# Start-up ordering of the hybrid decode/prefill step: a handshake for the vector engine's clears, initial `x_rows` copies moved to the gpsimd queue, and vector drains regrouped around waits

A Trainium2 kernel in raw Bass, reviewed for correctness before it was run.

## The reference

~~~python
import math
import jax, jax.numpy as jnp
from jax import lax
import numpy as np
D_MODEL = 1024
BATCH = 1
SEQ = 512
DEPTH = 2
DEC_BATCH = 8
DEC_SEQ = 1
PAST_LEN = 512
PAGE_SIZE = 128
D_MIX = D_MODEL
ATTN_WIDTH = D_MIX // 2
CONV_CH = D_MIX - ATTN_WIDTH
HEAD_DIM = 64
N_HEADS = ATTN_WIDTH // (2 * HEAD_DIM)
N_SUB = 2 * N_HEADS
V_DIM = 2 * HEAD_DIM
ROT_DIM = HEAD_DIM // 4
ROPE_THETA = 500000.0
CONV_W = 31
CONV_BUF = CONV_W - 1
N_GROUPS = 4
EXP_PER_GROUP = 4
N_EXPERTS = N_GROUPS * EXP_PER_GROUP
TOP_K = 2
D_EXPERT = D_MODEL // 2
Q_BLOCK = 128
EPS = 1e-6
D_IN = 3 * ATTN_WIDTH + 2 * CONV_CH
kernel_name = 'hymba_diffattn_conformer_hiermoe_step'
def rmsnorm(x, g):
    xf = x.astype(jnp.float32)
    y = xf * lax.rsqrt(jnp.mean(xf * xf, axis=-1, keepdims=True) + EPS)
    return (y * g.astype(jnp.float32)).astype(x.dtype)
def layernorm(x, g, b):
    xf = x.astype(jnp.float32)
    mu = jnp.mean(xf, axis=-1, keepdims=True)
    xc = xf - mu
    y = xc * lax.rsqrt(jnp.mean(xc * xc, axis=-1, keepdims=True) + EPS)
    return (y * g.astype(jnp.float32) + b.astype(jnp.float32)).astype(x.dtype)
def rope_partial(x, pos):
    inv = jnp.power(ROPE_THETA, -jnp.arange(0, ROT_DIM, 2, dtype=jnp.float32) / ROT_DIM)
    ang = pos.astype(jnp.float32)[:, None] * inv[None, :]
    cos = jnp.cos(ang)[None, :, None, :]
    sin = jnp.sin(ang)[None, :, None, :]
    xr = x[..., :ROT_DIM].astype(jnp.float32)
    x1, x2 = xr[..., :ROT_DIM // 2], xr[..., ROT_DIM // 2:]
    rot = jnp.concatenate([x1 * cos - x2 * sin, x2 * cos + x1 * sin], axis=-1)
    return jnp.concatenate([rot.astype(x.dtype), x[..., ROT_DIM:]], axis=-1)
def project(h, w_in, q_g, k_g, pos):
    B, T, _ = h.shape
    z = h @ w_in
    q, k, v, a, gt = jnp.split(z, [ATTN_WIDTH, 2 * ATTN_WIDTH, 3 * ATTN_WIDTH, 3 * ATTN_WIDTH + CONV_CH], axis=-1)
    q = rope_partial(rmsnorm(q.reshape(B, T, N_SUB, HEAD_DIM), q_g), pos)
    k = rope_partial(rmsnorm(k.reshape(B, T, N_SUB, HEAD_DIM), k_g), pos)
    v = v.reshape(B, T, N_HEADS, V_DIM)
    u = a * jax.nn.sigmoid(gt)
    return q, k, v, u
def diff_lambda(lq1, lk1, lq2, lk2, lam_init):
    f = jnp.float32
    return (jnp.exp(jnp.sum(lq1.astype(f) * lk1.astype(f))) -
            jnp.exp(jnp.sum(lq2.astype(f) * lk2.astype(f))) + lam_init)
def diff_attend(q, k, v, q_pos, k_pos, lam):
    s = jnp.einsum('bqhd,bkhd->bhqk', q, k, preferred_element_type=jnp.float32) * (HEAD_DIM ** -0.5)
    s = jnp.where(k_pos[None, :] <= q_pos[:, None], s, -jnp.inf)
    p = jax.nn.softmax(s, axis=-1)
    B, _, Tq, Tk = p.shape
    p = p.reshape(B, N_HEADS, 2, Tq, Tk)
    a = (p[:, :, 0] - lam * p[:, :, 1]).astype(v.dtype)
    return jnp.einsum('bhqk,bkhe->bqhe', a, v)
def prompt_attention(q, k, v, lam):
    B, S = q.shape[0], q.shape[1]
    nb = S // Q_BLOCK
    qb = q.reshape(B, nb, Q_BLOCK, N_SUB, HEAD_DIM).transpose(1, 0, 2, 3, 4)
    k_pos = jnp.arange(S, dtype=jnp.int32)
    def blk(args):
        qi, i = args
        q_pos = i * Q_BLOCK + jnp.arange(Q_BLOCK, dtype=jnp.int32)
        return diff_attend(qi, k, v, q_pos, k_pos, lam)
    o = lax.map(blk, (qb, jnp.arange(nb, dtype=jnp.int32)))
    return o.transpose(1, 0, 2, 3, 4).reshape(B, S, N_HEADS, V_DIM)
def diff_finish(o, sub_g, lam_init):
    B, T = o.shape[0], o.shape[1]
    return (rmsnorm(o, sub_g) * (1.0 - lam_init)).reshape(B, T, ATTN_WIDTH)
def conv_branch(u_ext, w, b, ln_g, ln_b):
    y = lax.conv_general_dilated(u_ext, w[:, None, :], window_strides=(1,), padding='VALID',
                                 dimension_numbers=('NWC', 'WIO', 'NWC'),
                                 feature_group_count=CONV_CH) + b
    return jax.nn.silu(layernorm(y, ln_g, ln_b))
def hier_moe(h, w_rg, w_re, w_gate, w_up, w_down):
    B, T, D = h.shape
    x = h.reshape(B * T, D)
    gp = jax.nn.softmax((x @ w_rg).astype(jnp.float32), axis=-1)
    g_idx = jnp.argmax(gp, axis=-1)
    g_w = jnp.max(gp, axis=-1)
    el = (x @ w_re).astype(jnp.float32).reshape(-1, N_GROUPS, EXP_PER_GROUP)
    el = jnp.take_along_axis(el, g_idx[:, None, None], axis=1)[:, 0]
    tv, ti = lax.top_k(el, TOP_K)
    tw = jax.nn.softmax(tv, axis=-1) * g_w[:, None]
    eidx = g_idx[:, None] * EXP_PER_GROUP + ti
    gates = jnp.sum(jax.nn.one_hot(eidx, N_EXPERTS, dtype=jnp.float32) * tw[..., None], axis=1)
    hg = jnp.einsum('nd,edf->nef', x, w_gate)
    hu = jnp.einsum('nd,edf->nef', x, w_up)
    act = jax.nn.silu(hg) * hu * gates[..., None].astype(x.dtype)
    y = jnp.einsum('nef,efd->nd', act, w_down)
    return y.reshape(B, T, D)
def setup_inputs(seed: int = 0) -> dict:
    key = jax.random.key(seed)
    ks = jax.random.split(key, 32)
    f = jnp.float32
    n_pages = PAST_LEN // PAGE_SIZE
    n_phys = (DEC_BATCH * n_pages * 5) // 4
    nrm = lambda k, shape, s: jax.random.normal(k, shape, f) * s
    perm = jax.random.permutation(ks[5], n_phys)[:DEC_BATCH * n_pages]
    return {
        'x_prompt': nrm(ks[0], (BATCH, SEQ, D_MODEL), 1.0),
        'x_sample': nrm(ks[1], (DEC_BATCH, DEC_SEQ, D_MODEL), 1.0),
        'cache_k': nrm(ks[2], (DEPTH, n_phys, PAGE_SIZE, N_SUB, HEAD_DIM), 1.0),
        'cache_v': nrm(ks[3], (DEPTH, n_phys, PAGE_SIZE, N_HEADS, V_DIM), 1.0),
        'state_conv': nrm(ks[4], (DEPTH, DEC_BATCH, CONV_BUF, CONV_CH), 0.5),
        'page_table': perm.reshape(DEC_BATCH, n_pages).astype(jnp.int32),
        'norm1_g': 1.0 + nrm(ks[6], (DEPTH, D_MODEL), 0.02),
        'w_in': nrm(ks[7], (DEPTH, D_MODEL, D_IN), D_MODEL ** -0.5),
        'q_norm_g': 1.0 + nrm(ks[8], (DEPTH, HEAD_DIM), 0.02),
        'k_norm_g': 1.0 + nrm(ks[9], (DEPTH, HEAD_DIM), 0.02),
        'lam_q1': nrm(ks[10], (DEPTH, HEAD_DIM), 0.1),
        'lam_k1': nrm(ks[11], (DEPTH, HEAD_DIM), 0.1),
        'lam_q2': nrm(ks[12], (DEPTH, HEAD_DIM), 0.1),
        'lam_k2': nrm(ks[13], (DEPTH, HEAD_DIM), 0.1),
        'subln_g': 1.0 + nrm(ks[14], (DEPTH, V_DIM), 0.02),
        'conv_w': nrm(ks[15], (DEPTH, CONV_W, CONV_CH), CONV_W ** -0.5),
        'conv_b': nrm(ks[16], (DEPTH, CONV_CH), 0.02),
        'conv_ln_g': 1.0 + nrm(ks[17], (DEPTH, CONV_CH), 0.02),
        'conv_ln_b': nrm(ks[18], (DEPTH, CONV_CH), 0.02),
        'w_out': nrm(ks[19], (DEPTH, D_MIX, D_MODEL), D_MIX ** -0.5),
        'norm2_g': 1.0 + nrm(ks[20], (DEPTH, D_MODEL), 0.02),
        'w_router_group': nrm(ks[21], (DEPTH, D_MODEL, N_GROUPS), D_MODEL ** -0.5),
        'w_router_expert': nrm(ks[22], (DEPTH, D_MODEL, N_EXPERTS), D_MODEL ** -0.5),
        'w_gate': nrm(ks[23], (DEPTH, N_EXPERTS, D_MODEL, D_EXPERT), D_MODEL ** -0.5),
        'w_up': nrm(ks[24], (DEPTH, N_EXPERTS, D_MODEL, D_EXPERT), D_MODEL ** -0.5),
        'w_down': nrm(ks[25], (DEPTH, N_EXPERTS, D_EXPERT, D_MODEL), D_EXPERT ** -0.5),
    }
def reference(x_prompt, x_sample, cache_k, cache_v, state_conv, page_table,
              norm1_g, w_in, q_norm_g, k_norm_g, lam_q1, lam_k1, lam_q2, lam_k2, subln_g,
              conv_w, conv_b, conv_ln_g, conv_ln_b, w_out, norm2_g,
              w_router_group, w_router_expert, w_gate, w_up, w_down):
    B, S, D = x_prompt.shape
    DB, T = x_sample.shape[0], x_sample.shape[1]
    past = page_table.shape[1] * cache_k.shape[2]
    pos_p = jnp.arange(S, dtype=jnp.int32)
    pos_s = past + jnp.arange(T, dtype=jnp.int32)
    kpos_s = jnp.arange(past + T, dtype=jnp.int32)
    xp, xs = x_prompt, x_sample
    kp_l, vp_l, cp_l, ks_l, vs_l, cs_l = [], [], [], [], [], []
    for l in range(DEPTH):
        lam_init = 0.8 - 0.6 * math.exp(-0.3 * l)
        lam = diff_lambda(lam_q1[l], lam_k1[l], lam_q2[l], lam_k2[l], lam_init)
        h = rmsnorm(xp, norm1_g[l])
        q, k, v, u = project(h, w_in[l], q_norm_g[l], k_norm_g[l], pos_p)
        att = diff_finish(prompt_attention(q, k, v, lam), subln_g[l], lam_init)
        u_ext = jnp.pad(u, ((0, 0), (CONV_BUF, 0), (0, 0)))
        cnv = conv_branch(u_ext, conv_w[l], conv_b[l], conv_ln_g[l], conv_ln_b[l])
        xp = xp + jnp.concatenate([att, cnv], axis=-1) @ w_out[l]
        xp = xp + hier_moe(rmsnorm(xp, norm2_g[l]), w_router_group[l], w_router_expert[l],
                           w_gate[l], w_up[l], w_down[l])
        kp_l.append(k); vp_l.append(v); cp_l.append(u_ext[:, -CONV_BUF:])
        h = rmsnorm(xs, norm1_g[l])
        q, k, v, u = project(h, w_in[l], q_norm_g[l], k_norm_g[l], pos_s)
        k_past = cache_k[l, page_table].reshape(DB, past, N_SUB, HEAD_DIM)
        v_past = cache_v[l, page_table].reshape(DB, past, N_HEADS, V_DIM)
        k_all = jnp.concatenate([k_past, k], axis=1)
        v_all = jnp.concatenate([v_past, v], axis=1)
        att = diff_finish(diff_attend(q, k_all, v_all, pos_s, kpos_s, lam), subln_g[l], lam_init)
        u_ext = jnp.concatenate([state_conv[l], u], axis=1)
        cnv = conv_branch(u_ext, conv_w[l], conv_b[l], conv_ln_g[l], conv_ln_b[l])
        xs = xs + jnp.concatenate([att, cnv], axis=-1) @ w_out[l]
        xs = xs + hier_moe(rmsnorm(xs, norm2_g[l]), w_router_group[l], w_router_expert[l],
                           w_gate[l], w_up[l], w_down[l])
        ks_l.append(k); vs_l.append(v); cs_l.append(u_ext[:, -CONV_BUF:])
    return (xp, xs, jnp.stack(kp_l), jnp.stack(vp_l), jnp.stack(cp_l),
            jnp.stack(ks_l), jnp.stack(vs_l), jnp.stack(cs_l))
_drawn_inputs = setup_inputs
def setup_inputs(seed=0):
    import zlib
    import numpy as np
    out = dict(_drawn_inputs(seed))
    spreads = {}
    factors = {'subln_g': 15.433,
     'conv_ln_g': 7.567,
     'conv_ln_b': 16.23,
     'q_norm_g': 4.775,
     'lam_q1': 2.728,
     'lam_k1': 3.981,
     'norm2_g': 7.205}
    for name, (base, spread) in spreads.items():
        noise = np.random.default_rng([zlib.crc32(name.encode()), seed]).standard_normal(out[name].shape)
        drawn = base * np.exp(spread * noise) if base else spread * noise
        out[name] = __import__('jax').numpy.asarray(drawn.astype(out[name].dtype))
    for name, factor in factors.items():
        out[name] = (out[name] * factor).astype(out[name].dtype)
    return out
~~~

## The kernel before

This version failed with a data race:

~~~text
RaceCondition: Single-core race (core 0)
WRITE(ss) without proper synchronization with prior op WRITE(ss) which is DVE instruction #2, but this WRITE is only synchronized with DVE instructions through #0.
Prior Instruction I-3553 : DVE Memset out=[dt.float32@ss_set:[[16, 128], [1, 16]]] mode=Const constant=1065353216 
Current Instruction I-2657 : ACT Activation wait:S[x_in]>=R[Activation_tmp_2654] out=[dt.float32@feat_set:[[4160, 128], [520, 2], [1, 512]], dt.float32@ss_set:[[16, 128], [1, 1]]] in=[dt.float32@x_set:[[5120, 128], [1, 1024]], 0, 1, 0] func=ActivationFunctionType.Square 
~~~

Parts that the change does not touch are left out, as marked.

~~~python
import math
from contextlib import ExitStack
import numpy as np
import concourse.bass as bass
from concourse import mybir
ALU = mybir.AluOpType
ACT = mybir.ActivationFunctionType
AX = mybir.AxisListType.X
F32 = mybir.dt.float32
BF16 = mybir.dt.bfloat16
I32 = mybir.dt.int32
U32 = mybir.dt.uint32
P = 128
D = 1024
KC = D // P
SEQ, DEC = 512, 8
TOK = SEQ + DEC
TILES = SEQ // P + 1
SAMPLE = TILES - 1
DEPTH = 2
HEADS, SUBS, HD, VD = 4, 8, 64, 128
AW = 512
PAGES = 4
N_PHYS = 40
PAST = PAGES * P
TAPS = 31
BUF = TAPS - 1
CH = 4
GROUPS, EPG, EXPERTS = 4, 4, 16
F = 512
FC = F // P
EPS = 1e-6
SCALE = HD ** -0.5
ROT = 8
THETA = 500000.0
RSQRT_SEED = 0x5F3759DF
SLOTS = 6
SLOT_LOADS = 1 + EXPERTS // 2
MAX_SPILL = 8
SPILL_J = 4
PAY = 6
N_PARAM_DMAS = 22
BIG = 3.0e38
def const_layout():
    at, out = 0, {}
    for name, width in (("ident", P), ("before", P), ("ones", P), ("causal", P), ("iota", P),
                        ("cos", TILES * ROT), ("sin", TILES * ROT), ("own_seq", DEC * SUBS),
                        ("row_seq", DEC), ("pair", DEC * HEADS), ("even", 1), ("odd", 1), ("in_seq", 4),
                        ("pad_row", 1), ("valid", TILES), ("expert_of", EXPERTS * SPILL_J),
                        ("spill_j", EXPERTS * SPILL_J), ("spill_no", MAX_SPILL),
# ... lines 51 to 54 left out
def const_table():
# ... lines 56 to 66 left out
    put("iota", np.tile(p, (P, 1)))
# ... lines 68 to 79 left out
    put("row_seq", own.transpose(1, 2, 0).reshape(DEC * SUBS, DEC))
    pair = np.zeros((DEC, SUBS, DEC, HEADS))
    for i in b:
        for j in h:
            pair[i, j, i, j // 2] = 1
    put("pair", pair.reshape(DEC * SUBS, DEC * HEADS))
    put("even", np.tile([1, 0], DEC * HEADS)[:, None])
    put("odd", np.tile([0, 1], DEC * HEADS)[:, None])
    put("in_seq", np.kron(np.eye(4), np.ones((BUF, 1))))
    put("pad_row", TOK + p[:, None])
    valid = np.ones((P, TILES))
    valid[DEC:, SAMPLE] = 0
    put("valid", valid)
    put("expert_of", np.tile(np.repeat(np.arange(EXPERTS), SPILL_J), (P, 1)))
    put("spill_j", np.tile(P * np.tile(np.arange(1, SPILL_J + 1), EXPERTS), (P, 1)))
    put("spill_no", np.tile(np.arange(1, MAX_SPILL + 1), (P, 1)))
# ... lines 96 to 102 left out
def hybrid_step(nc, a, o, x_rows, xn_rows):
# ... lines 104 to 115 left out
    with ExitStack() as ctx:
        def sb(name, shape, dt=F32):
            return ctx.enter_context(nc.sbuf_tensor(name, shape, dt))
        def sem(name):
            return ctx.enter_context(nc.semaphore(name))
        x = sb("x", [P, TILES, D])
        feat = sb("feat", [P, KC, TOK])
        ring = sb("ring", [P, SLOTS, KC * AW])
        w_last = sb("w_last", [P, KC * AW])
        v_rows = sb("v_rows", [P, TILES, AW])
        qk_t = sb("qk_t", [P, 2, HEADS, AW])
        u_t = sb("u_t", [P, CH, BUF + SEQ])
        conv = sb("conv", [P, CH, TOK])
        probs = sb("probs", [P, 4, AW])
        const = sb("const", [P, const_width])
# ... lines 131 to 148 left out
        qk_new = qk_t[0:DEC, 0, 2, :]
        o_rows = u_t[:, 0, BUF:]
        o_sq = u_t[:, 1, BUF:]
        probs_flat = probs[:, :, :].rearrange("p s n -> p (s n)")
        s_dec = probs_flat[0:DEC * SUBS, 0:PAST + 1]
        p_dec = probs_flat[0:DEC * SUBS, 1024:1024 + PAST + 1]
        rs_conv = probs_flat[:, 0:TOK]
        qk_flat = qk_t[:, :, :, :].rearrange("p a h n -> p (a h n)")
        xe = qk_flat[:, 0:2 * D].rearrange("p (s n) -> p s n", s=2)
# ... lines 158 to 184 left out
        zs = sb("zs", [P, 2, 2])
        rz = sb("rz", [P, 2, HEADS])
        sn = sb("sn", [DEC, SUBS])
        sn_x = sb("sn_x", [DEC, DEC * SUBS])
        c_dec = u_t[0:DEC * SUBS, 2, BUF:BUF + 40]
        a_dec = u_t[:, 2, BUF + 128:BUF + 256].rearrange("p (g n) -> p g n", g=PAGES)
        a_new = u_t[0:DEC, 2, BUF + 256:BUF + 288]
        o_dec = u_t[:, 3, BUF:BUF + 96].rearrange("p (s n) -> p s n", s=3)
        pick = conv_flat[:, 0:480].rearrange("p (s n) -> p s n", s=6)
        slot_f = conv_flat[:, 1680:1824].rearrange("p (e c) -> p e c", c=3 + PAY)
        logit = conv_flat[:, 528:628].rearrange("p (t n) -> p t n", t=TILES)
        few = conv_flat[:, 628:708].rearrange("p (s t) -> p s t", t=TILES)
        key = conv_flat[:, 708:788].rearrange("p (t e) -> p t e", t=TILES)
        pay = conv_flat[:, 788:1028].bitcast(BF16).rearrange("p (t e c) -> p t e c", t=TILES, c=PAY)
        hot = conv_flat[:, 1040:1680].bitcast(BF16).rearrange("p (s t n) -> p s t n", s=2, n=P)
        gate = sb("gate", [P, EXPERTS + 1])
        rows_g = sb("rows_g", [P, EXPERTS + 1], U32)
        sp_f = sb("sp_f", [P, 3 * MAX_SPILL + 4])
        sp_i = sb("sp_i", [1, MAX_SPILL + 4], I32)
        cnt = sb("cnt", [P, EXPERTS])
        pt = sb("pt", [1, DEC * PAGES], I32)
        bank = [ctx.enter_context(nc.psum_tensor(f"bank{i}", [P, 512], F32)) for i in range(8)]
        start_in = sem("start_in")
        layer_go = sem("layer_go")
        slot_in = [sem(f"slot_in{s}") for s in range(SLOTS)]
        slot_used = [sem(f"slot_used{s}") for s in range(SLOTS)]
        last_in = sem("last_in")
        x_in = sem("x_in")
        x_again = sem("x_again")
        page_in = [sem(f"page_in{s}") for s in range(8)]
        k_used = sem("k_used")
        v_used = sem("v_used")
        params_in = sem("params_in")
        vec_ps = sem("vec_ps")
        vec_ok = sem("vec_ok")
        lam_sum = sem("lam_sum")
        lam_exp = sem("lam_exp")
        sq_ok = sem("sq_ok")
        rs_ok = sem("rs_ok")
        xn_ok = sem("xn_ok")
        turn_ps = sem("turn_ps")
# ... lines 226 to 303 left out
        y_ok = sem("y_ok")
        y_add = sem("y_add")
        sp_w = sem("sp_w")
        sp_hot = sem("sp_hot")
# ... lines 308 to 327 left out
        rows_of = [P] * SAMPLE + [DEC]
        items = [(qt, h) for qt in range(SAMPLE) for h in range(HEADS)]
        def cols(t):
            return slice(t * P, t * P + rows_of[t])
        block = ctx.enter_context(nc.Block())
        @block.sync
        def _(sp):
            def unit(weights, s, load, l):
                dst = ring[:, s, :].rearrange("p (c n) -> p c n", n=weights.shape[3])
                sp.wait_ge(slot_used[s], l * SLOT_LOADS + load + 1)
                sp.sem_inc(tick, 1)
                sp.dma_start(dst, weights.rearrange("a p c n -> p (a c) n"))\
                    .then_inc(slot_in[s], 16)
            for s in range(SLOTS):
                sp.sem_inc(slot_used[s], 1)
            sp.dma_start(const[:, :], a["const"]).then_inc(start_in, 16)
            sp.dma_start(pt[:, :], a["page_table"].rearrange("(a b) g -> a (b g)", a=1)).then_inc(start_in, 16)
            sp.dma_start(x_rows[0:SEQ, :], a["x_prompt"].rearrange("b s d -> (b s) d")).then_inc(start_in, 16)
            sp.dma_start(x_rows[SEQ:TOK, :], a["x_sample"].rearrange("b s d -> (b s) d")).then_inc(start_in, 16)
            sp.dma_start(x_rows[TOK:TOK + P, :], a["x_prompt"].rearrange("b s d -> (b s) d")[0:P, :])\
                .then_inc(start_in, 16)
            sp.wait_ge(start_in, 80)
            sp.sem_inc(layer_go, 1)
            with sp.Fori(0, DEPTH) as l:
                for s, u in enumerate((3, 4, 0, 1, 2)):
                    unit(w_in[bass.ds(l, 1), :, :, u * AW:(u + 1) * AW], s, 0, l)
                sp.wait_ge(layer_go, l + 1)
                sp.sem_inc(tick, 1)
                sp.dma_start(x[:, 0:4, :], x_rows[0:SEQ, :].rearrange("(t p) n -> p t n", p=P)).then_inc(x_in, 16)
                sp.dma_start(x[0:DEC, 4, :], x_rows[SEQ:TOK, :]).then_inc(x_in, 16)
                unit(w_out[bass.ds(l, 1), :, :, 0:AW], 5, 0, l)
                def page(cache, s, i):
                    n = sp.value_load(pt[0:1, bass.ds(i, 1)], min_val=0, max_val=N_PHYS - 1)
                    sp.dma_start(pages[:, s, :], cache[bass.ds(l * N_PHYS + n, 1)].rearrange("a p n -> p (a n)"))\
                        .then_inc(page_in[s], 16)
                sp.wait_ge(turn_ps, l * 10 + 10)
                sp.sem_inc(tick, 1)
                for j in range(8):
                    page(cache_k, j, j)
# ... lines 367 to 390 left out
                sp.sem_inc(tick, 1)
                sp.dma_start(x[:, 0:4, :], x_rows[0:SEQ, :].rearrange("(t p) n -> p t n", p=P)).then_inc(x_again, 16)
                sp.dma_start(x[0:DEC, 4, :], x_rows[SEQ:TOK, :]).then_inc(x_again, 16)
                with sp.Fori(0, EXPERTS // 2) as g:
                    for half in range(2):
# ... lines 396 to 406 left out
                        for j, w in enumerate((w_gate, w_up, w_down)):
                            sp.dma_start(ring[:, j, :].rearrange("p (c n) -> p c n", n=w.shape[3]),
                                         w[bass.ds(l * EXPERTS + e, 1)].rearrange("a p c n -> p (a c) n"))\
                                .then_inc(sp_w, 16)
                        sp.wait_ge(sp_dn, before + i + 1)
                        sp.sem_inc(tick, 1)
            sp.wait_ge(layer_go, DEPTH + 1)
            sp.dma_start(o["y_prompt"].rearrange("b s d -> (b s) d"), x_rows[0:SEQ, :]).then_inc(final_out, 16)
            sp.dma_start(o["y_sample"].rearrange("b s d -> (b s) d"), x_rows[SEQ:TOK, :]).then_inc(final_out, 16)
            sp.wait_ge(final_out, 32)
            sp.wait_ge(u_out, DEPTH * 48)
            sp.wait_ge(v_out, DEPTH * 80)
            sp.wait_ge(k_out, DEPTH * 80)
        @block.tensor
        def _(pe):
            def turn(dst, src, rows):
                return pe.transpose(dst, src, ident[0:rows, 0:rows])
            pe.wait_ge(start_in, 80)
            pe.sem_inc(v_used, 2)
            with pe.Fori(0, DEPTH) as l:
                pe.wait_ge(params_in, l * 16 * N_PARAM_DMAS + 16 * N_PARAM_DMAS)
                pe.sem_inc(pe_tick, 1)
                turn(bank[0][:, 0:29], vec_rows[0:29, :], 29)
                for c in range(CH):
                    mm = turn(bank[1][:, c * TAPS:(c + 1) * TAPS], conv_w_rows[:, c * P:(c + 1) * P], TAPS)
                mm.then_inc(vec_ps, 1)
                for t in range(TILES):
                    pe.wait_ge(xn_ok, l * TILES + t + 1)
                    for g in range(2):
                        b = 4 + 2 * (t % 2) + g
                        if t >= 2:
                            pe.wait_ge(feat_ok, l * 10 + 2 * (t - 2) + g + 1)
                        if t == SAMPLE:
                            pe.sem_inc(pe_tick, 1)
                        for c in range(4):
# ... lines 442 to 446 left out
                for c in range(CH):
                    if c >= 2:
                        pe.wait_ge(u_ok, l * CH + c - 1)
                    for half in range(2):
# ... lines 451 to 453 left out
                        for k in range(KC):
                            w = ring[:, half, k * AW + c * P:k * AW + (c + 1) * P]
                            pe.matmul(main[:, :], w, feat[:, k, 0:SEQ], start=(k == 0), stop=(k == KC - 1))
                            mm = pe.matmul(smp, w, feat[:, k, SEQ:TOK], start=(k == 0), stop=(k == KC - 1))
                        if c == CH - 1:
                            mm.then_inc(slot_used[half], 1)
# ... lines 460 to 491 left out
                def turn_qk(i):
# ... lines 493 to 495 left out
                    for j in range(2):
                        for h in range(HEADS):
                            mm = turn(bank[5 + j][:, h * P:(h + 1) * P], qk_rows[:, j, h * P:(h + 1) * P], P)
                    mm.then_inc(qkt_ps, 1)
# ... lines 500 to 560 left out
                def turn_o(qt):
                    pe.wait_ge(o_ok, l * 2 * SAMPLE + 2 * qt + 2)
                    if qt >= 1:
                        pe.wait_ge(ot_ok, l * SAMPLE + qt)
                    for h in range(HEADS):
                        mm = turn(bank[7][:, h * P:(h + 1) * P], o_rows[:, h * P:(h + 1) * P], P)
                    mm.then_inc(ot_ps, 1)
                pe.wait_ge(rep_ok, l * DEC + DEC)
# ... lines 569 to 582 left out
                for c in range(CH):
                    mm = pe.matmul(bank[1][:, 0:DEC], ones, conv[:, c, SEQ:TOK], start=(c == 0), stop=(c == CH - 1))
                mm.then_inc(mean_ps, 1)
                turn_o(SAMPLE - 1)
# ... lines 587 to 595 left out
                for c in range(CH):
                    mm = pe.matmul(bank[1][:, 0:DEC], ones, feat[:, 4 + c, SEQ:TOK], start=(c == 0), stop=(c == CH - 1))
                mm.then_inc(var_ps, 1)
                pe.wait_ge(dec_c, l + 1)
# ... lines 600 to 605 left out
                pe.wait_ge(dec_ok, l + 1)
                for h in range(HEADS):
                    pe.matmul(bank[3][:, h * DEC:(h + 1) * DEC], v_rows[0:DEC, SAMPLE, h * P:(h + 1) * P],
                              a_new[:, h:DEC * HEADS:HEADS], start=(h == 0), stop=False, skip_group_check=True)
                with pe.Fori(0, 4) as g:
                    for half in range(2):
                        for j in range(4):
                            s = half * 4 + j
                            pe.wait_ge(page_in[s], l * 128 + g * 16 + 80)
                            for h in range(HEADS):
                                mm = pe.matmul(bank[3][:, bass.ds(g * 2 + (h * DEC + half), 1)],
                                               pages[:, s, h * P:(h + 1) * P],
                                               a_dec[:, j, bass.ds(g * 2 * HEADS + (half * HEADS + h), 1)],
                                               start=False, stop=False, skip_group_check=True)
                        mm.then_inc(v_used, 1)
# ... lines 621 to 763 left out
                                mm = pe.matmul(bank[2 + j][:, :], xe_t[:, 0, k, :], ring[:, j, k * F:(k + 1) * F],
                                               start=(k == 0), stop=(k == KC - 1))
                        mm.then_inc(sp_gu, 1)
                        pe.wait_ge(sp_hid, m + 1)
                        for c in range(FC):
                            mm = turn(bank[6][:, c * P:(c + 1) * P], hid[:, 0, c * P:(c + 1) * P], P)
                        mm.then_inc(sp_ht, 1)
                        pe.wait_ge(sp_htok, m + 1)
                        for k in range(FC):
                            for j in range(2):
                                mm = pe.matmul(bank[j][:, :], hid_t[:, 0, k, :],
                                               ring[:, 2, k * D + j * F:k * D + (j + 1) * F],
                                               start=(k == 0), stop=(k == FC - 1))
                        mm.then_inc(sp_dn, 1)
                pe.wait_ge(layer_go, l + 2)
        @block.scalar
        def _(act):
            act.wait_ge(start_in, 80)
            act.sem_inc(y_ok, 1)
            with act.Fori(0, DEPTH) as l:
                act.wait_ge(layer_go, l + 1)
                at_l = bass.ds(l, 1)
                for name, row, n in (("norm1_g", G1, 8), ("norm2_g", G2, 8), ("conv_b", CB, 4), ("conv_ln_g", LG, 4),
                                     ("conv_ln_b", LB, 4), ("subln_g", SUB, 1)):
                    act.dma_start(vec_rows[row:row + n, :],
                                  a[name][at_l].rearrange("a (c p) -> (a c) p", p=P)).then_inc(params_in, 16)
                for j, name in enumerate(("q_norm_g", "k_norm_g", "lam_q1", "lam_k1", "lam_q2", "lam_k2")):
                    act.dma_start(head_rows[:, j, :] if j < 2 else lam_vec[:, j - 2, :], a[name][at_l].to_broadcast([P, HD])).then_inc(params_in, 16)
                act.dma_start(lam_rows[:, :], a["lam_init"][at_l].to_broadcast([P, 2])).then_inc(params_in, 16)
                act.dma_start(conv_w_rows, a["conv_w"][at_l].rearrange("a w c -> (a w) c")).then_inc(params_in, 16)
                act.dma_start(w_route[:, :, 0:GROUPS], a["w_router_group"][at_l]
                              .rearrange("a (c p) n -> p (a c) n", p=P)).then_inc(params_in, 16)
                act.dma_start(w_route[:, :, GROUPS:], a["w_router_expert"][at_l]
                              .rearrange("a (c p) n -> p (a c) n", p=P)).then_inc(params_in, 16)
                for j in range(2):
# ... lines 799 to 846 left out
                def keys_out(i):
# ... lines 848 to 852 left out
                    if i >= 1:
# ... lines 854 to 856 left out
                        for j in range(2):
                            last = act.activation(qk_t[:, j, :, cols(t)],
                                                  bank[5 + j][:, :].rearrange("p (h n) -> p h n", h=HEADS), ACT.Copy)
                        last.then_inc(qkt_ok, 1)
                def replicate(b):
# ... lines 862 to 900 left out
                def heads_out(qt):
                    act.wait_ge(ot_ps, l * SAMPLE + qt + 1)
                    act.activation(feat[:, 0:HEADS, cols(qt)], bank[7][:, :].rearrange("p (h n) -> p h n", h=HEADS),
                                   ACT.Copy, scale=vec[:, SUB + 1:SUB + 2]).then_inc(ot_ok, 1)
                exps(0)
# ... lines 906 to 921 left out
                act.activation(rs_conv[:, 0:SEQ], bank[0][:, :], ACT.Sqrt, bias=cs("eps"), scale=1.0 / AW)
                act.activation(rs_conv[:, SEQ:TOK], bank[1][:, 0:DEC], ACT.Sqrt, bias=cs("eps"), scale=1.0 / AW)\
                    .then_inc(std_ok, 1)
                act.wait_ge(cn_ok, l + 1)
# ... lines 926 to 929 left out
                for t in range(TILES):
# ... lines 931 to 934 left out
                    act.activation(conv[0:n, 0:2, 0:AW], x[0:n, t, :].rearrange("p (s n) -> p s n", s=2), ACT.Square,
                                   accum_out=ss[0:n, t:t + 1]).then_inc(sq2_ok, 1)
                    act.dma_start(x_rows[t * P:t * P + n, :], x[0:n, t, :]).then_inc(rows_out, 16)
                    act.wait_ge(xn2_ok, l * TILES + t + 1)
                    act.dma_start(xn_rows[t * P:t * P + n, :], x[0:n, t, :]).then_inc(rows_out, 16)
# ... lines 940 to 950 left out
                def y_half(b, n, e):
                    act.wait_ge(dn_ps, n + 1)
                    act.wait_ge(y_add, n * 16 + 16)
                    act.activation(ye[:, b, 0:F], bank[0][:, :], ACT.Copy, scale=gate[:, bass.ds(e, 1)])\
                        .then_inc(y_ok, 1)
# ... lines 956 to 972 left out
                act.wait_ge(spill_ok, l + 1)
                act.sem_inc(act_tick, 1)
                n_spill = act.value_load(sp_i[0:1, 0:1], min_val=0, max_val=MAX_SPILL)
                before = act.value_load(sp_i[0:1, 1:2], min_val=0, max_val=DEPTH * MAX_SPILL)
                with act.If(n_spill > 0):
                    with act.Fori(0, n_spill) as i:
                        m = act.snap(before + i)
                        act.wait_ge(sp_gu, m + 1)
                        act.activation(hid[:, 0, :], bank[2][:, :], ACT.Silu).then_inc(sp_silu, 1)
                        act.wait_ge(sp_ht, m + 1)
                        act.activation(hid_t[:, 0, :, :], bank[6][:, :].rearrange("p (c n) -> p c n", c=FC), ACT.Copy)\
                            .then_inc(sp_htok, 1)
                        act.wait_ge(sp_dn, m + 1)
                        act.activation(ye[:, 0, 0:F], bank[0][:, :], ACT.Copy, scale=gate[:, EXPERTS:EXPERTS + 1])\
                            .then_inc(sp_y, 1)
        @block.gpsimd
        def _(pool):
            pool.wait_ge(start_in, 80)
            pool.sem_inc(y_add, 32)
            with pool.Fori(0, DEPTH) as l:
                with pool.Fori(0, 4) as g:
                    for half in range(2):
                        for j in range(4):
                            pool.wait_ge(page_in[half * 4 + j], l * 128 + g * 16 + 16)
                        pool.wait_ge(rep_ok, l * DEC + g * 2 + (half + 1))
                        pool.wait_ge(prod_read, l * DEC + g * 2 + (half + 1))
                        pool.tensor_tensor(
                            qk_prod[:, half, :, :], pages[:, half * 4:half * 4 + 4, :],
                            q_rep[:, half:half + 1, :].to_broadcast([P, PAGES, AW]), ALU.mult)\
                            .then_inc(k_used, 1)
                pool.wait_ge(rows_out, l * 160 + 160)
                pool.wait_ge(idx_ok, l + 1)
                pool.sem_inc(pool_tick, 1)
                def gather(e):
                    b = e % 2
                    if e >= 2:
                        pool.wait_ge(xt_ps, l * 32 + 2 * (e - 2) + 2)
                        pool.sem_inc(pool_tick, 1)
                    pool.indirect_dma_start(out=xe[:, b, :], out_offset=None, in_=xn_rows[:, :],
                                            in_offset=bass.IndirectOffsetOnAxis(ap=rows_g[:, e:e + 1], axis=0),
                                            bounds_check=TOK - 1, oob_is_err=False).then_inc(xe_in[b], 16)
                def add_rows(e):
                    b = e % 2
                    pool.wait_ge(y_ok, l * 32 + 2 * e + 3)
                    pool.wait_ge(y_add, l * 256 + 16 * e + 32)
                    pool.sem_inc(pool_tick, 1)
                    pool.indirect_dma_start(out=x_rows[:, :],
                                            out_offset=bass.IndirectOffsetOnAxis(ap=rows_g[:, e:e + 1], axis=0),
                                            in_=ye[:, b, :], in_offset=None, compute_op=ALU.add)\
                        .then_inc(y_add, 16)
                gather(0)
                gather(1)
                for e in range(EXPERTS):
                    if e + 2 < EXPERTS:
                        gather(e + 2)
                    add_rows(e)
                pool.wait_ge(y_add, l * 256 + 288)
                pool.wait_ge(spill_ok, l + 1)
                pool.sem_inc(pool_tick, 1)
                n_spill = pool.value_load(sp_i[0:1, 0:1], min_val=0, max_val=MAX_SPILL)
                before = pool.value_load(sp_i[0:1, 1:2], min_val=0, max_val=DEPTH * MAX_SPILL)
                with pool.If(n_spill > 0):
                    with pool.Fori(0, n_spill) as i:
# ... lines 1036 to 1038 left out
                        pool.indirect_dma_start(
                            out=xe[:, 0, :], out_offset=None, in_=xn_rows[:, :],
                            in_offset=bass.IndirectOffsetOnAxis(ap=rows_g[:, EXPERTS:EXPERTS + 1], axis=0),
                            bounds_check=TOK - 1, oob_is_err=False).then_inc(sp_xe, 16)
                        pool.wait_ge(sp_y, m * 2 + 2)
                        pool.sem_inc(pool_tick, 1)
                        pool.indirect_dma_start(
                            out=x_rows[:, :],
                            out_offset=bass.IndirectOffsetOnAxis(ap=rows_g[:, EXPERTS:EXPERTS + 1], axis=0),
                            in_=ye[:, 0, :], in_offset=None, compute_op=ALU.add).then_inc(sp_add, 16)
# ... lines 1049 to 1051 left out
        def _(v):
            def tt(out, in0, in1, op):
                return v.tensor_tensor(out, in0, in1, op)
            def rsqrt(out, ssum, n, scale, rows=P):
                m, r, t = tmp[0:rows, 0:n], out, newton[0:rows, 0:n]
                v.tensor_scalar(m, ssum, scale, EPS, ALU.mult, ALU.add)
                v.drain()
                v.tensor_scalar(t.bitcast(I32), m.bitcast(I32), 1, None, ALU.logical_shift_right)
                v.drain()
                v.tensor_scalar(r.bitcast(I32), t.bitcast(I32), -1.0, float(RSQRT_SEED), ALU.mult, ALU.add)
                v.drain()
                for _ in range(3):
                    v.scalar_tensor_tensor(t, r, -0.5, r, ALU.mult, ALU.mult)
                    v.drain()
                    tt(t, t, m, ALU.mult)
                    v.drain()
                    v.scalar_tensor_tensor(r, t, 1.5, r, ALU.add, ALU.mult)
                    v.drain()
            v.wait_ge(start_in, 80)
            v.sem_inc(prod_read, 2)
            v.memset(u_t[:, :, 0:BUF], 0.0)
            v.memset(ss[:, :], 1.0)
            v.memset(sp_f[:, :], 0.0)
            v.drain()
            with v.Fori(0, DEPTH) as l:
                v.wait_ge(x_in, l * 32 + 32)
                for t in (2, 3):
                    v.tensor_tensor_reduce(out=feat[:, 2 * t:2 * t + 2, 0:AW],
                                           in0=x[:, t, :].rearrange("p (s n) -> p s n", s=2),
                                           in1=x[:, t, :].rearrange("p (s n) -> p s n", s=2), scale=1.0, scalar=0.0,
                                           op0=ALU.mult, op1=ALU.add, accum_out=ss[:, t:t + 1])
                v.wait_ge(sq_ok, l + 1)
                v.drain()
                rsqrt(rs[:, 0:TILES], ss[:, 0:TILES], TILES, 1.0 / D)
                for t in range(TILES):
                    n = rows_of[t]
                    v.tensor_scalar(x[0:n, t, :], x[0:n, t, :], rs[0:n, t:t + 1], None, ALU.mult).then_inc(xn_ok, 1)
                v.wait_ge(vec_ps, l + 1)
                v.tensor_copy(vec[:, 0:29], bank[0][:, 0:29])
                v.tensor_copy(conv_w[:, :, :], bank[1][:, 0:CH * TAPS].rearrange("p (c w) -> p c w", c=CH))\
                    .then_inc(vec_ok, 1)
                v.tensor_tensor_reduce(out=qk_prod[:, 0, 0, 0:HD], in0=lam_vec[:, 0, :], in1=lam_vec[:, 1, :],
                                       scale=1.0, scalar=0.0, op0=ALU.mult, op1=ALU.add, accum_out=small[:, 0:1])
                v.tensor_tensor_reduce(out=qk_prod[:, 0, 1, 0:HD], in0=lam_vec[:, 2, :], in1=lam_vec[:, 3, :],
                                       scale=1.0, scalar=0.0, op0=ALU.mult, op1=ALU.add, accum_out=small[:, 1:2])
                v.drain().then_inc(lam_sum, 1)
                tt(vec[:, SUB + 1:SUB + 2], vec[:, SUB:SUB + 1], lam_rows[:, 1:2], ALU.mult)
                for t in range(TILES):
                    n = rows_of[t]
                    for g in range(2):
# ... lines 1102 to 1116 left out
                    acc = conv[:, c, 0:SEQ]
                    v.drain()
                    v.tensor_scalar(acc, u_t[:, c, 0:SEQ], conv_w[:, c, 0:1], vec[:, CB + c:CB + c + 1],
                                    ALU.mult, ALU.add)
                    v.drain()
                    with v.Fori(1, TAPS) as w:
                        v.scalar_tensor_tensor(acc, u_t[:, c, bass.ds(w, SEQ)], conv_w[:, c, bass.ds(w, 1)], acc,
                                               ALU.mult, ALU.add)
                        v.drain()
                def rows_norm(i):
                    t = order[i]
                    n = rows_of[t]
                    v.wait_ge(qsq_ok, l * TILES + i + 1)
                    v.tensor_reduce(ss[0:n, 0:16], qk_sq[0:n, :, :].rearrange("p s (h d) -> p (s h) d", d=HD), AX,
                                    ALU.add)
                    v.drain()
                    rsqrt(rs[0:n, 0:16], ss[0:n, 0:16], 16, 1.0 / HD, n)
                    if i >= 1:
                        v.wait_ge(k_out, l * 80 + 16 * i)
                    if i == 1:
                        v.drain()
                    if i >= 2:
                        v.wait_ge(qkt_ps, l * SAMPLE + i - 1)
                    for j in range(2):
                        last = tt(qk_rows[0:n, j, :].rearrange("p (h d) -> p h d", d=HD),
                                  bank[2 * (i % 2) + j][0:n, :].rearrange("p (h d) -> p h d", d=HD),
                                  rs[0:n, 8 * j:8 * j + 8].unsqueeze(2).to_broadcast([n, SUBS, HD]), ALU.mult)
                    last.then_inc(qk_free, 1)
                    v.drain()
                    for j in range(2):
                        q4 = qk_rows[0:n, j, :].rearrange("p (h d) -> p h d", d=HD)
                        tt(q4, q4, head_rows[0:n, j:j + 1, :].to_broadcast([n, SUBS, HD]), ALU.mult)
                    v.drain()
                    both = qk_rows[0:n, :, :].rearrange("p s (h d) -> p (s h) d", d=HD)
                    x1, x2 = both[:, :, 0:ROT], both[:, :, ROT:2 * ROT]
                    tab = [cs(name)[0:n, t * ROT:(t + 1) * ROT].unsqueeze(1).to_broadcast([n, 16, ROT])
                           for name in ("cos", "sin")]
                    r = [rope[0:n, j, :].rearrange("p (h d) -> p h d", d=ROT) for j in range(4)]
# ... lines 1155 to 1160 left out
                    tt(x2, r[2], r[3], ALU.add)
                    v.drain().then_inc(qk_ok, 1)
                    v.engine_nop().then_inc(qsq_read, 1)
                def score_sums(b):
                    v.wait_ge(k_used, l * DEC + b + 1)
                    for g in range(PAGES):
                        last = v.tensor_reduce(sc_dec[:, g, b * SUBS:(b + 1) * SUBS],
                                               qk_prod[:, b % 2, g, :].rearrange("p (h d) -> p h d", d=HD), AX, ALU.add)
                    last.then_inc(prod_read, 1)
                tt(state[:, :, :], state[:, :, :], state_w.unsqueeze(1).to_broadcast([4 * BUF, 2, AW]), ALU.mult)\
                    .then_inc(st_ok, 1)
                glu(0)
                convolve(0)
                glu(1)
                convolve(1)
                glu(2)
                glu(3)
                v.wait_ge(st_ps, l + 1)
                for c in range(CH):
                    y = conv[:, c, SEQ:TOK]
                    v.drain()
                    v.tensor_scalar(y, u_smp[:, c, :], conv_w[:, c, BUF:TAPS], vec[:, CB + c:CB + c + 1],
                                    ALU.mult, ALU.add)
                    v.drain()
                    last = tt(y, y, bank[7][:, c * DEC:(c + 1) * DEC], ALU.add)
                last.then_inc(conv_ok, 1)
                rows_norm(0)
                v.tensor_copy(q_smp, qk_rows[0:DEC, 0, :]).then_inc(q_smp_ok, 1)
                tt(qk_new, qk_rows[0:DEC, 0, :], qk_rows[0:DEC, 1, :], ALU.mult)
                v.drain()
                v.tensor_reduce(sn[:, :], qk_new.rearrange("p (h d) -> p h d", d=HD), AX, ALU.add)
                v.drain()
                tt(sn_x[:, :].rearrange("p (b h) -> p b h", h=SUBS),
                   sn[:, :].unsqueeze(1).to_broadcast([DEC, DEC, SUBS]),
                   cs("own_seq", DEC).rearrange("p (b h) -> p b h", h=SUBS), ALU.mult)
                convolve(2)
                rows_norm(1)
                rows_norm(2)
# ... lines 1199 to 1217 left out
                    v.drain()
                    for j in range(2):
                        v.tensor_reduce(mx[:, n % 2, 2 + j:3 + j], bank[2 * (n % 2) + j][:, 0:width], AX, ALU.max)
                    v.drain()
                    v.tensor_scalar(mx[:, n % 2, 0:2], mx[:, n % 2, 2:4], -SCALE, None, ALU.mult).then_inc(max_ok, 1)
                def softmax_b(n):
                    qt, h = items[n]
                    width = (qt + 1) * P
                    v.wait_ge(exp_ok, l * 16 + n + 1)
                    v.reciprocal(tmp[:, 0:2], zs[:, n % 2, :])
                    v.drain()
                    v.tensor_copy(rz[:, qt % 2, h:h + 1], tmp[:, 0:1])
                    v.tensor_scalar(tmp[:, 2:3], tmp[:, 1:2], zs[:, n % 2, 0:1], small[:, 4:5], ALU.mult, ALU.mult)
                    v.drain()
                    p0, p1 = probs[:, 2 * (n % 2), 0:width], probs[:, 2 * (n % 2) + 1, 0:width]
                    v.scalar_tensor_tensor(p0, p1, tmp[:, 2:3], p0, ALU.mult, ALU.add).then_inc(a_ok, 1)
                def finish_rows(qt):
                    v.wait_ge(pv_ps, l * 16 + 4 * qt + 4)
                    if qt >= 1:
                        v.wait_ge(ot_ps, l * SAMPLE + qt)
                    o3 = o_rows.rearrange("p (h n) -> p h n", h=HEADS)
                    v.drain()
                    tt(o3, bank[6][:, :].rearrange("p (h n) -> p h n", h=HEADS),
                       rz[:, qt % 2, :].unsqueeze(2).to_broadcast([P, HEADS, P]), ALU.mult).then_inc(o_ok, 1)
                    v.drain()
                    tt(o_sq, o_rows, o_rows, ALU.mult)
                    v.drain()
                    v.tensor_reduce(ss[:, 0:4], o_sq.rearrange("p (h n) -> p h n", h=HEADS), AX, ALU.add)
                    v.drain()
                    rsqrt(rs[:, 0:4], ss[:, 0:4], 4, 1.0 / VD)
                    tt(o3, o3, rs[:, 0:4].unsqueeze(2).to_broadcast([P, HEADS, P]), ALU.mult).then_inc(o_ok, 1)
                v.wait_ge(ut_ps, l + 1)
                softmax_a(0)
                for n in range(16):
                    if n + 1 < 16:
                        softmax_a(n + 1)
                    softmax_b(n)
                    if n == 4:
                        score_sums(6)
# ... lines 1257 to 1261 left out
                v.scalar_tensor_tensor(conv[:, :, 0:SEQ], bank[0][:, :].unsqueeze(1).to_broadcast([P, CH, SEQ]),
                                       -1.0 / AW, conv[:, :, 0:SEQ], ALU.mult, ALU.add)
                v.scalar_tensor_tensor(conv[:, :, SEQ:TOK], bank[1][:, 0:DEC].unsqueeze(1).to_broadcast([P, CH, DEC]),
                                       -1.0 / AW, conv[:, :, SEQ:TOK], ALU.mult, ALU.add).then_inc(xc_ok, 1)
                finish_rows(SAMPLE - 1)
                v.wait_ge(dec_s, l + 1)
# ... lines 1268 to 1271 left out
                R = DEC * SUBS
# ... lines 1273 to 1288 left out
                v.drain()
                tt(conv[:, :, :], conv[:, :, :], rs_conv.unsqueeze(1).to_broadcast([P, CH, TOK]), ALU.mult)\
                    .then_inc(cn_ok, 1)
                v.wait_ge(dec_o, l + 1)
# ... lines 1293 to 1298 left out
                v.drain()
                v.tensor_scalar(feat[:, 0:HEADS, SEQ:TOK], o_dec[:, 0, :].rearrange("p (h b) -> p h b", h=HEADS),
                                vec[:, SUB + 1:SUB + 2], None, ALU.mult).then_inc(dec_f, 1)
                v.wait_ge(x_again, l * 32 + 32)
# ... lines 1303 to 1432 left out
                S = MAX_SPILL
# ... lines 1434 to 1466 left out
                def y_half(b, n, e):
                    v.wait_ge(dn_ps, n + 1)
                    v.wait_ge(y_add, n * 16 + 16)
                    v.tensor_scalar(ye[:, b, F:], bank[1][:, :], gate[:, bass.ds(e, 1)], None, ALU.mult)\
                        .then_inc(y_ok, 1)
# ... lines 1472 to 1510 left out
_INS = ["x_prompt", "x_sample", "cache_k", "cache_v", "state_conv", "page_table", "norm1_g", "w_in", "q_norm_g",
        "k_norm_g", "lam_q1", "lam_k1", "lam_q2", "lam_k2", "subln_g", "conv_w", "conv_b", "conv_ln_g", "conv_ln_b",
        "w_out", "norm2_g", "w_router_group", "w_router_expert", "w_gate", "w_up", "w_down"]
_OUTS = [("y_prompt", (1, SEQ, D)), ("y_sample", (DEC, 1, D)), ("k_prompt", (DEPTH, 1, SEQ, SUBS, HD)),
         ("v_prompt", (DEPTH, 1, SEQ, HEADS, VD)), ("conv_prompt", (DEPTH, 1, BUF, AW)),
         ("k_sample", (DEPTH, DEC, 1, SUBS, HD)), ("v_sample", (DEPTH, DEC, 1, HEADS, VD)),
         ("conv_sample", (DEPTH, DEC, BUF, AW))]
def kernel(**inputs):
# ... lines 1519 to 1522 left out
    def give(name, value):
        arrays[f"in_{name}"] = value
        aps[name] = nc.dram_tensor(f"in_{name}", value.shape, mybir.dt.from_np(value.dtype), kind="ExternalInput").ap()
# ... lines 1526 to 1530 left out
    outs = {name: nc.dram_tensor(f"out_{name}", shape, F32, kind="ExternalOutput").ap() for name, shape in _OUTS}
    x_rows = nc.dram_tensor("x_rows", (TOK + P, D), F32, kind="Internal").ap()
    xn_rows = nc.dram_tensor("xn_rows", (TOK, D), F32, kind="Internal").ap()
    hybrid_step(nc, aps, outs, x_rows, xn_rows)
    r = _run(nc, [arrays], core_ids=[0])
    return tuple(r.results[0][f"out_{name}"] for name, _ in _OUTS)
~~~

## The change

The scalar engine's first Square may write `ss` only after the vector engine has cleared it, so the drain behind the clears now raises `clear_ok` and the scalar engine waits for it before its layer loop. The two prompt copies into `x_rows` go out on the gpsimd queue, and their completions supply the 32 counts that `y_add` used to receive from a bare increment. Drains on the vector engine move ahead of the semaphore waits beside them, so the pipeline empties while the engine would be waiting anyway. The sample convolution tail keeps one drain in front of its loop in place of one per channel.

~~~diff
--- before.py
+++ after.py
@@ -204,8 +204,9 @@
         cnt = sb("cnt", [P, EXPERTS])
         pt = sb("pt", [1, DEC * PAGES], I32)
         bank = [ctx.enter_context(nc.psum_tensor(f"bank{i}", [P, 512], F32)) for i in range(8)]
         start_in = sem("start_in")
+        clear_ok = sem("clear_ok")
         layer_go = sem("layer_go")
         slot_in = [sem(f"slot_in{s}") for s in range(SLOTS)]
         slot_used = [sem(f"slot_used{s}") for s in range(SLOTS)]
         last_in = sem("last_in")
@@ -341,13 +342,11 @@
             for s in range(SLOTS):
                 sp.sem_inc(slot_used[s], 1)
             sp.dma_start(const[:, :], a["const"]).then_inc(start_in, 16)
             sp.dma_start(pt[:, :], a["page_table"].rearrange("(a b) g -> a (b g)", a=1)).then_inc(start_in, 16)
-            sp.dma_start(x_rows[0:SEQ, :], a["x_prompt"].rearrange("b s d -> (b s) d")).then_inc(start_in, 16)
             sp.dma_start(x_rows[SEQ:TOK, :], a["x_sample"].rearrange("b s d -> (b s) d")).then_inc(start_in, 16)
-            sp.dma_start(x_rows[TOK:TOK + P, :], a["x_prompt"].rearrange("b s d -> (b s) d")[0:P, :])\
-                .then_inc(start_in, 16)
-            sp.wait_ge(start_in, 80)
+            sp.wait_ge(start_in, 48)
+            sp.wait_ge(y_add, 32)
             sp.sem_inc(layer_go, 1)
             with sp.Fori(0, DEPTH) as l:
                 for s, u in enumerate((3, 4, 0, 1, 2)):
                     unit(w_in[bass.ds(l, 1), :, :, u * AW:(u + 1) * AW], s, 0, l)
@@ -420,9 +419,9 @@
         @block.tensor
         def _(pe):
             def turn(dst, src, rows):
                 return pe.transpose(dst, src, ident[0:rows, 0:rows])
-            pe.wait_ge(start_in, 80)
+            pe.wait_ge(start_in, 48)
             pe.sem_inc(v_used, 2)
             with pe.Fori(0, DEPTH) as l:
                 pe.wait_ge(params_in, l * 16 * N_PARAM_DMAS + 16 * N_PARAM_DMAS)
                 pe.sem_inc(pe_tick, 1)
@@ -777,9 +776,10 @@
                         mm.then_inc(sp_dn, 1)
                 pe.wait_ge(layer_go, l + 2)
         @block.scalar
         def _(act):
-            act.wait_ge(start_in, 80)
+            act.wait_ge(start_in, 48)
+            act.wait_ge(clear_ok, 1)
             act.sem_inc(y_ok, 1)
             with act.Fori(0, DEPTH) as l:
                 act.wait_ge(layer_go, l + 1)
                 at_l = bass.ds(l, 1)
@@ -986,10 +986,12 @@
                         act.activation(ye[:, 0, 0:F], bank[0][:, :], ACT.Copy, scale=gate[:, EXPERTS:EXPERTS + 1])\
                             .then_inc(sp_y, 1)
         @block.gpsimd
         def _(pool):
-            pool.wait_ge(start_in, 80)
-            pool.sem_inc(y_add, 32)
+            pool.dma_start(x_rows[0:SEQ, :], a["x_prompt"].rearrange("b s d -> (b s) d")).then_inc(y_add, 16)
+            pool.dma_start(x_rows[TOK:TOK + P, :], a["x_prompt"].rearrange("b s d -> (b s) d")[0:P, :])\
+                .then_inc(y_add, 16)
+            pool.wait_ge(start_in, 48)
             with pool.Fori(0, DEPTH) as l:
                 with pool.Fori(0, 4) as g:
                     for half in range(2):
                         for j in range(4):
@@ -1066,23 +1068,23 @@
                     tt(t, t, m, ALU.mult)
                     v.drain()
                     v.scalar_tensor_tensor(r, t, 1.5, r, ALU.add, ALU.mult)
                     v.drain()
-            v.wait_ge(start_in, 80)
+            v.wait_ge(start_in, 48)
             v.sem_inc(prod_read, 2)
             v.memset(u_t[:, :, 0:BUF], 0.0)
             v.memset(ss[:, :], 1.0)
             v.memset(sp_f[:, :], 0.0)
-            v.drain()
+            v.drain().then_inc(clear_ok, 1)
             with v.Fori(0, DEPTH) as l:
                 v.wait_ge(x_in, l * 32 + 32)
                 for t in (2, 3):
                     v.tensor_tensor_reduce(out=feat[:, 2 * t:2 * t + 2, 0:AW],
                                            in0=x[:, t, :].rearrange("p (s n) -> p s n", s=2),
                                            in1=x[:, t, :].rearrange("p (s n) -> p s n", s=2), scale=1.0, scalar=0.0,
                                            op0=ALU.mult, op1=ALU.add, accum_out=ss[:, t:t + 1])
+                v.drain()
                 v.wait_ge(sq_ok, l + 1)
-                v.drain()
                 rsqrt(rs[:, 0:TILES], ss[:, 0:TILES], TILES, 1.0 / D)
                 for t in range(TILES):
                     n = rows_of[t]
                     v.tensor_scalar(x[0:n, t, :], x[0:n, t, :], rs[0:n, t:t + 1], None, ALU.mult).then_inc(xn_ok, 1)
@@ -1130,12 +1132,12 @@
                     v.tensor_reduce(ss[0:n, 0:16], qk_sq[0:n, :, :].rearrange("p s (h d) -> p (s h) d", d=HD), AX,
                                     ALU.add)
                     v.drain()
                     rsqrt(rs[0:n, 0:16], ss[0:n, 0:16], 16, 1.0 / HD, n)
+                    if i == 1:
+                        v.drain()
                     if i >= 1:
                         v.wait_ge(k_out, l * 80 + 16 * i)
-                    if i == 1:
-                        v.drain()
                     if i >= 2:
                         v.wait_ge(qkt_ps, l * SAMPLE + i - 1)
                     for j in range(2):
                         last = tt(qk_rows[0:n, j, :].rearrange("p (h d) -> p h d", d=HD),
@@ -1174,12 +1176,12 @@
                 glu(1)
                 convolve(1)
                 glu(2)
                 glu(3)
+                v.drain()
                 v.wait_ge(st_ps, l + 1)
                 for c in range(CH):
                     y = conv[:, c, SEQ:TOK]
-                    v.drain()
                     v.tensor_scalar(y, u_smp[:, c, :], conv_w[:, c, BUF:TAPS], vec[:, CB + c:CB + c + 1],
                                     ALU.mult, ALU.add)
                     v.drain()
                     last = tt(y, y, bank[7][:, c * DEC:(c + 1) * DEC], ALU.add)
@@ -1231,13 +1233,13 @@
                     v.drain()
                     p0, p1 = probs[:, 2 * (n % 2), 0:width], probs[:, 2 * (n % 2) + 1, 0:width]
                     v.scalar_tensor_tensor(p0, p1, tmp[:, 2:3], p0, ALU.mult, ALU.add).then_inc(a_ok, 1)
                 def finish_rows(qt):
+                    o3 = o_rows.rearrange("p (h n) -> p h n", h=HEADS)
+                    v.drain()
                     v.wait_ge(pv_ps, l * 16 + 4 * qt + 4)
                     if qt >= 1:
                         v.wait_ge(ot_ps, l * SAMPLE + qt)
-                    o3 = o_rows.rearrange("p (h n) -> p h n", h=HEADS)
-                    v.drain()
                     tt(o3, bank[6][:, :].rearrange("p (h n) -> p h n", h=HEADS),
                        rz[:, qt % 2, :].unsqueeze(2).to_broadcast([P, HEADS, P]), ALU.mult).then_inc(o_ok, 1)
                     v.drain()
                     tt(o_sq, o_rows, o_rows, ALU.mult)
~~~

## The check

The check is the build for the chip, then a run in the instruction-level simulator with its race detector on. The run must end, and the outputs must be finite and agree with the reference within bounds. The ways it can end:

A. it passes
B. a data race: two accesses to the same memory (SBUF, PSUM or DRAM) that nothing orders, a PSUM bank conflict among them
C. a semaphore race: a wait that different increments can meet, or an increment or clear that is not ordered with a wait and can change what the wait sees
D. deadlock or hang: instructions wait on each other for ever, whether the build finds the cycle, the simulator stops, or the run times out
E. NaN or inf turns up in an output or on the way
F. wrong values: finite, but they differ from the reference by more than the check allows
G. a read of memory that was never written or still holds another tile's data, or an access out of bounds
H. the build refuses the kernel: no space, an operand or instruction that the hardware rules do not allow, or a check of the builder such as low-precision accumulation
I. the chip stops the program with an error

## The review, before the run

**The reported race.** `v.memset(ss[:, :], 1.0)` ran on DVE with nothing ordering it before ACT's `accum_out` write. Now `v.drain().then_inc(clear_ok, 1)` follows all three memsets. `act.wait_ge(clear_ok, 1)` stands before ACT's layer loop, followed by `act.sem_inc(y_ok, 1)`. One increment meets one wait, outside the loop, so the race is closed. DVE's own sums write `ss` columns 2 and 3, which the reported ACT write at column 0 does not touch.

**`start_in`.** Three DMAs remain on it (`const`, `pt`, `x_sample`), which gives 48. All five engine preambles now wait for 48. No DMA in front of those waits depends on another engine.

**`x_rows` at start.** The gpsimd queue writes rows 0..511 and 520..647, and SP writes 512..519. These are disjoint. SP waits for `start_in` 48 and `y_add` 32 before `sp.sem_inc(layer_go, 1)`. Every read into `x` follows `layer_go`, as do ACT's DMAs. The first scatter-add waits for `l * 256 + 16 * e + 32`, which is 32. The pad rows are therefore initialised before any accumulate reads them.

**`y_add` counts.** The seed is 2 × 16 = 32, and each layer adds 16 × 16 = 256. The end-of-layer wait `l * 256 + 288` fits both layers. The `y_half` wait `n * 16 + 16` at expert e (layer 0) needs adds 0..e-2 done: 32 + 16(e-1) = 16e + 16. That is right for two `ye` buffers.

**Doubtful spot.** At n = 0 the `y_half` wait is 16, and two DMAs in flight on one semaphore could reach 16 with neither finished. The Trainium skill's DMA page warns that an intermediate count does not tell which bytes have landed. Here SP has already waited for the full 32. ACT reaches `y_half` through `layer_go`, and DVE reaches it through `x_in`, which SP issues after `layer_go`. Both increments therefore precede the partial wait. Only a detector that ignores that ordering would object.

**`sq_ok`.** The drain now precedes the wait. It covers DVE's two sums, and the wait covers ACT's writes. `rsqrt` reads `ss` only after both.

**`rows_norm`.** `rsqrt` already ends in a drain, and only waits lie between it and the `qk_rows` write. The `i == 1` drain is redundant in either position.

**Sample convolution.** The drain after `glu(3)` covers all `u_smp` columns. Each channel writes its own `conv[:, c, SEQ:TOK]`. The drain between `tensor_scalar` and `tt` remains, so the read-after-write inside a channel is ordered. That drain also finishes the previous channel's `tt`, so `conv_ok` on the last `tt` stands for all four.

**`finish_rows`.** The drain precedes the `pv_ps` and `ot_ps` waits. `rz` comes from earlier DVE copies, so the drain still orders it. `bank[6]` and the reuse of `o_rows` are held by the waits.

**Deadlock.** Gpsimd issues its copies with no wait. SP needs those and its own DMAs, DVE needs `start_in`, and ACT needs DVE's drain. There is no cycle.

**Uninitialised data.** `ss` column 4 beyond the eight sample rows is 1.0 in layer 0 and holds finite sums afterwards. Gather rows that are out of bounds leave old `qk_t` data, which the key copies filled completely.

**Numerics and build.** No arithmetic changed. One semaphore was added, and the DRAM-to-DRAM copies are contiguous 4 KiB rows.

**Least trust.** The earlier run stopped at one of ACT's first Square instructions, so almost all of the kernel is unproved in this form, including parts not shown. In the changed code the least trusted place is the `y_add` seed.

A 0.56, B 0.20, C 0.07, D 0.04, E 0.02, F 0.06, G 0.02, H 0.02, I 0.01

Forecast: A

## The result

The version passed the check.

## Why

**The reported race.** The earlier run decides this place. It stopped on an ACT Square writing `ss` that was "only synchronized with DVE instructions through #0", while `v.memset(ss[:, :], 1.0)` was DVE instruction #2. In the new version `v.drain().then_inc(clear_ok, 1)` stands behind all three memsets, and `act.wait_ge(clear_ok, 1)` stands before ACT's layer loop. One increment meets one wait, and neither is inside a loop.

The carrier of the increment matters. The Trainium skill's PSUM page says that a drain waits for its engine to go idle, while an increment on a trailing nop can fire with earlier work still in flight. Putting the increment on the memset of `u_t` would have left the `ss` clear outside the wait (not run).

**`x_rows` and `layer_go`.** Gpsimd now writes rows 0 to 511 and 520 to 647, and SP writes rows 512 to 519. SP waits for `start_in` at 48 (three DMAs of 16) and for `y_add` at 32 (two DMAs of 16) before `sp.sem_inc(layer_go, 1)`. SP's loads of `x` wait for `layer_go`. Without `sp.wait_ge(y_add, 32)`, those loads could read rows that gpsimd was still writing (not run). A leftover `start_in` wait of 80 could never be met by 48 (not run).

**The `y_add` count.** The seed stays at 32, so the later waits keep their meaning. `add_rows` waits for `l * 256 + 16 * e + 32`, which is 32 for the first add and 288 for the first add of layer 1. Each add waits for all earlier ones, so only one add counts at a time.

The seed itself is two DMAs in flight on one semaphore. `y_half` at n = 0 waits for 16, which a mixture of partial completions could supply. SP's wait for 32 comes first: ACT is behind `layer_go`, and DVE is behind `x_in`, whose DMAs SP issues after `layer_go`. With `pool.sem_inc(y_add, 32)` kept beside the two DMAs, 32 on `y_add` would no longer have stood for the two copies (not run).

**The moved drains.** In the first norm, the drain covers DVE's two sums and `v.wait_ge(sq_ok, l + 1)` covers ACT's part. Both precede `rsqrt`. In `rows_norm` and `finish_rows`, only waits, and no DVE work, come between the moved drain and the instruction it guards.

In the sample convolution, one drain after `glu(3)` precedes the loop. Each channel writes its own `conv[:, c, SEQ:TOK]`, and the drain between `tensor_scalar` and `tt` remains. That inner drain also retires the previous channel's `tt`, so `conv_ok` on the last one stands for all four. Removing the inner drain too would have left nothing to order `tt`'s read of `y` behind its write (not run).

**Not settled.** The two runs differ in several edits, so they do not show which edits beyond the `clear_ok` pair were needed. They do not show that the moved drains change any result. No output shows whether a spill trip under `n_spill > 0` was executed.

## On a chip

A simulator pass leaves open whether the explicit drains alone order DVE's read-after-write chains on silicon: the VectorE page measured stale reads between consecutive DVE ops and lists a semaphore, an intervening op or strict ordering as cures, while the PSUM page says a drain waits for the engine to go idle. DMA completion timing on the two-DMA `y_add` seed is also not shown on a chip; its protection there rests on the code, SP's wait for the full 32.

## The review in hindsight

The forecast was right. The step that decided it was following `clear_ok` from the drain behind the memsets to ACT's wait, together with the counts for `start_in` (48) and `y_add` (32 plus 256 per layer).

The review also found a delicate new arrangement, the `y_half` wait of 16 against two DMAs in flight. It closed it with code: the full wait in SP, then `layer_go` for ACT and `x_in` for DVE. The pass agrees with that reading.

There is one small flaw. The review speaks of "the reported ACT write at column 0". The message prints only `dt.float32@ss_set:[[16, 128], [1, 1]]`, which gives a shape of one column and shows no column number. That the reported race is closed does not depend on it, because `ss[:, :]` clears every column. That ACT's write keeps clear of DVE's columns 2 and 3 does depend on it; the ACT code is not printed, and the pass is consistent with that reading.

## What to carry to other kernels

When one engine clears a buffer at start-up and another writes it later, hang the increment on a drain behind the last clear and make the other engine wait for it before its loop. When a bare increment that seeds a semaphore is replaced by DMA completions, recount every wait on that semaphore, and check that each smaller wait, on every engine that has one, is ordered behind a wait for the full seed. The DMA page says that an intermediate count does not tell which bytes have landed.
